# A change to a kernel

A Trainium2 kernel in raw Bass. Each change is traced through the code before it is run; then its result is given, and at the end why.

## The inputs

From the reference program:

~~~python
D_MODEL = 1024
BATCH = 1
SEQ = 256
DEPTH = 2
HEAD_DIM = 64
ROPE_THETA = 10000.0
EPS = 1e-6
F32 = jnp.float32
A_HEADS = 4
MOBA_BLOCK = 256
MOBA_TOPK = 3
MOBA_QCHUNK = 32
B_HEADS = 4
IDX_HEADS = 8
IDX_DIM = 64
DSA_TOPK_MAX = 256
DSA_QCHUNK = 64
C_HEADS = 4
C_VDIM = 2 * HEAD_DIM
DIFF_QCHUNK = 128
N_GROUPS = 4
EXPERTS_PER_GROUP = 8
N_EXPERTS = N_GROUPS * EXPERTS_PER_GROUP
EXPERT_TOPK = 2
D_EXPERT = 512
MOE_BLOCK = 256
A_W = A_HEADS * HEAD_DIM
B_W = B_HEADS * HEAD_DIM
C_QK_W = C_HEADS * HEAD_DIM
C_W = C_HEADS * C_VDIM
IN_SIZES = (A_W, A_W, A_W, B_W, B_W, B_W, IDX_HEADS * IDX_DIM, IDX_DIM, IDX_HEADS,
            C_QK_W, C_QK_W, C_QK_W, C_QK_W, C_W, D_MODEL, D_MODEL, D_MODEL)
D_IN = 3 * A_W + 3 * B_W + IDX_HEADS * IDX_DIM + IDX_DIM + IDX_HEADS + 4 * C_QK_W + C_W + 3 * D_MODEL
kernel_name = 'hybrid_moba_dsa_diffattn_hiermoe'
_drawn_inputs = setup_inputs
def setup_inputs(seed: int = 0) -> dict:
    key = jax.random.key(seed)
    ks = jax.random.split(key, 20)
    def nrm(k, shape, scale):
        return jax.random.normal(k, shape, F32) * scale
    return {
        'x': nrm(ks[0], (BATCH, SEQ, D_MODEL), 1.0),
        'norm_attn': 1.0 + nrm(ks[1], (DEPTH, D_MODEL), 0.02),
        'w_in': nrm(ks[2], (DEPTH, D_MODEL, D_IN), D_MODEL ** -0.5),
        'qk_gain': 1.0 + nrm(ks[3], (DEPTH, 6, HEAD_DIM), 0.02),
        'idx_k_gain': 1.0 + nrm(ks[4], (DEPTH, IDX_DIM), 0.02),
        'diff_lambda': nrm(ks[5], (DEPTH, 4, HEAD_DIM), 0.1),
        'diff_subln_gain': 1.0 + nrm(ks[6], (DEPTH, C_VDIM), 0.02),
        'w_proj_a': nrm(ks[7], (DEPTH, A_W, D_MODEL), A_W ** -0.5),
        'w_proj_b': nrm(ks[8], (DEPTH, B_W, D_MODEL), B_W ** -0.5),
        'w_proj_c': nrm(ks[9], (DEPTH, C_W, D_MODEL), C_W ** -0.5),
        'w_out': nrm(ks[10], (DEPTH, D_MODEL, D_MODEL), D_MODEL ** -0.5),
        'norm_ffn': 1.0 + nrm(ks[11], (DEPTH, D_MODEL), 0.02),
        'w_group': nrm(ks[12], (DEPTH, D_MODEL, N_GROUPS), D_MODEL ** -0.5),
        'b_group': nrm(ks[13], (DEPTH, N_GROUPS), 0.01),
        'w_router': nrm(ks[14], (DEPTH, D_MODEL, N_EXPERTS), D_MODEL ** -0.5),
        'b_router': nrm(ks[15], (DEPTH, N_EXPERTS), 0.01),
        'w_e_gate': nrm(ks[16], (DEPTH, N_EXPERTS, D_MODEL, D_EXPERT), D_MODEL ** -0.5),
        'w_e_up': nrm(ks[17], (DEPTH, N_EXPERTS, D_MODEL, D_EXPERT), D_MODEL ** -0.5),
        'w_e_down': nrm(ks[18], (DEPTH, N_EXPERTS, D_EXPERT, D_MODEL), D_EXPERT ** -0.5),
    }
def setup_inputs(seed=0):
    import zlib
    import numpy as np
    out = dict(_drawn_inputs(seed))
    spreads = {}
    factors = {'b_group': 8.101, 'b_router': 2.94}
    for name, (base, spread) in spreads.items():
        noise = np.random.default_rng([zlib.crc32(name.encode()), seed]).standard_normal(out[name].shape)
        drawn = base * np.exp(spread * noise) if base else spread * noise
        out[name] = jnp.asarray(drawn.astype(out[name].dtype))
    for name, factor in factors.items():
        out[name] = (out[name] * factor).astype(out[name].dtype)
    return out
~~~

## The kernel

This version passes the check below. Parts that the changes do not touch are left out, as marked.

~~~python
from contextlib import ExitStack
import concourse.bass as bass
from concourse import mybir
P = 128
T = 256
NT = T // P
D = 1024
KD = D // P
DEPTH = 2
HD = 64
EPS = 1e-6
SCALE = HD ** -0.5
NHEAD = 4
IDX_HEADS = 8
TOPK = min(256, T // 4)
CV = 2 * HD
# ... lines 17 to 19 left out
FE = 512
KF = FE // P
# ... lines 22 to 28 stand in the diff
QKV = GATES // W
MIX_RING = 4
MIX_SLABS = FULL + 1 + 4
QUARTERS = 4 * MIX_SLABS
QW = KD * W // 4
QBUFS = 4
LEAD = QBUFS - 1
# ... lines 36 to 41 stand in the diff
QA, VA, QB, VB, QI, KI, WI, Q1, K1, VC = 0, 512, 768, 1280, 1536, 2048, 2112, 2120, 2632, 3144
GROUPS = [
# ... lines 44 to 47 left out
    (Q1, 1, 8, 4, 17, 5),
# ... lines 49 to 55 stand in the diff
T_CHUNKS = 13
T_GROUP = [(0, 4), (4, 4), (8, 4), (12, 1), (0, 4), (4, 4)]
MAPS = [("idx", t, T_QI + 2 * g, None) for t in range(NT) for g in range(2)]
# ... lines 59 to 63 left out
UNIT_OF = {}
# ... lines 65 to 67 left out
UNITS = len(UNIT_OF)
V_OF = {"A": VA, "B": VB, "C2": VC}
O_OF = {"A": 0, "B": 256, "C2": 512}
def _order():
    steps = []
    def piece(*chunks):
        steps.extend(("quarter", 4 * s + 2 * half + i) for s, half in chunks for i in range(2))
    def step(*names):
        steps.extend(names)
# ... lines 77 to 80 left out
    piece((3, 0), (3, 1))
    step(("turn", 1))
    piece((4, 0), (4, 1))
# ... lines 84 to 101 stand in the diff
    step(("turn", 5), ("scores", 8))
    piece((10, 0))
    step(("scores", 9))
# ... lines 105 to 115 left out
def trunk(nc, x, norm_attn, w_in, qk_gain, idx_k_gain, diff_lambda, diff_subln_gain, w_proj_a,
          w_proj_b, w_proj_c, w_out, norm_ffn, w_group, b_group, w_router, b_router,
          w_e_gate, w_e_up, w_e_down, c_square, c_rope, c_causal, c_row, c_lam, out):
    F = mybir.dt.float32
    FR = mybir.dt.float32r
# ... lines 121 to 124 left out
    AX = mybir.AxisListType
    ctx = ExitStack()
    with ctx:
        def sb(name, shape, dt=F):
            return ctx.enter_context(nc.sbuf_tensor(name, shape, dt))
        def sem(name):
            return ctx.enter_context(nc.semaphore(name))
        ring = [sb(f"ring{k}", [P, KD * W]) for k in range(MIX_RING)]
        w_hi = nc.alloc_sbuf_tensor_at("w_hi", [P, QBUFS, QW], FR, offset=nc.sbuf_base)
# ... lines 134 to 155 stand in the diff
        causal = sb("causal", [P, NT, T])
        row = sb("row", [P, 72])
        iota64, limits = row[:, 0:64], row[:, 64:67]
        lamc = sb("lamc", [P, DEPTH, 2])
# ... lines 160 to 165 left out
        subln = sb("subln", [P, CV])
        eps = sb("eps", [P, 1])
# ... lines 168 to 170 left out
        hss = sb("hss", [P, NT, NSUM])
        hrt = sb("hrt", [P, NT, NSUM])
        hrs = sb("hrs", [P, NT, NSUM])
        wis = sb("wis", [P, NT, IDX_HEADS])
        m8 = sb("m8", [P, 8])
        mx = sb("mx", [P, 2, NHEAD])
# ... lines 177 to 185 stand in the diff
        lg = sb("lg", [P, NT, NR])
# ... lines 187 to 227 left out
        bank = [ctx.enter_context(nc.psum_tensor(f"bank{b}", [P, 512], F)) for b in range(8)]
# ... lines 229 to 231 left out
        slab_loaded = [sem(f"slab_loaded{k}") for k in range(RING)]
        slab_credit = sem("slab_credit")
# ... lines 234 to 242 left out
        lo_done = sem("lo_done")
        quarter_mm = sem("quarter_mm")
        in_mm = sem("in_mm")
        in_evac = sem("in_evac")
        sums_ready = sem("sums_ready")
        roots_ready = sem("roots_ready")
        rotated = sem("rotated")
        qkT_mm = sem("qkT_mm")
        qkT_act = sem("qkT_act")
        map_mm = sem("map_mm")
        relu_done = sem("relu_done")
# ... lines 254 to 259 left out
        probT_dve = sem("probT_dve")
# ... lines 261 to 266 stand in the diff
        oT_mm = sem("oT_mm")
        oT_hi = sem("oT_hi")
        oT_lo = sem("oT_lo")
        branch_used = sem("branch_used")
        mT_mm = sem("mT_mm")
        mT_hi = sem("mT_hi")
        mT_lo = sem("mT_lo")
# ... lines 274 to 283 left out
        pick_ready = sem("pick_ready")
# ... lines 285 to 308 left out
        def count_of(eng, passes):
            return eng.snap(passes, min_val=0, max_val=4 * DEPTH)
# ... lines 311 to 322 stand in the diff
        @block.sync
        def _(sp):
# ... lines 325 to 331 left out
            with sp.Fori(0, DEPTH) as L:
# ... lines 333 to 347 left out
                w_in_v = w_in[L, :, :].rearrange("(p c) n -> p c n", c=KD)
# ... lines 349 to 355 stand in the diff
                    if n < FULL:
                        sp.dma_start(slab, w_in_v[:, :, W * n:W * n + W]).then_inc(slab_loaded[k], 16)
                    elif n == FULL:
                        sp.dma_start(ring[k][:, 0:KD * TAIL].rearrange("q (c n) -> q c n", c=KD),
                                     w_in_v[:, :, FULL * W:D_IN]).then_inc(slab_loaded[k], 16)
                    elif n < FULL + 3:
                        h = n - FULL - 1
                        for w, a, b in ((w_proj_a, 0, 2), (w_proj_b, 2, 4), (w_proj_c, 4, 8)):
                            sp.dma_start(slab[:, a:b, :],
                                         w[L, :, :].rearrange("(c p) n -> p c n", p=P)[:, :, h * W:h * W + W]).then_inc(slab_loaded[k], 16)
                    else:
# ... lines 367 to 393 stand in the diff
            sp.dma_start(out_view, xres[:, :, :]).then_inc(stored, 16)
            sp.wait_ge(stored, 16)
        @block.tensor
        def _(pe):
# ... lines 398 to 400 left out
            with pe.Fori(0, DEPTH) as L:
# ... lines 402 to 416 left out
                def quarter(n):
# ... lines 418 to 420 left out
                    for t in range(NT):
# ... lines 422 to 425 left out
                        for c in range(2):
                            k = 2 * qc + c
                            mm = parts(bank[t][:, 0:w], n, h_hi[:, k, P * t:P * t + P], h_lo[:, k, P * t:P * t + P],
                                       w * c, w, k == 0, k == KD - 1)
                        if t == 0 and qc == 3:
# ... lines 431 to 438 stand in the diff
                            mm.then_inc(oT_mm, 1)
                turned = [0]
# ... lines 441 to 446 stand in the diff
                            src = ki2[:, t, :] if g == 3 else qkv[:, t, col:col + P]
# ... lines 448 to 456 stand in the diff
                        pe.wait_ge(relu_done, NIDX * L + NIDX)
# ... lines 458 to 502 left out
                def branch_quarter(n):
                    h, qc = (n - BRANCH0) // 4, n % 4
                    r = 3 * h + min(qc, 2)
                    pe.wait_ge(lo_done, QUARTERS * L + n + 1)
# ... lines 507 to 512 stand in the diff
                                       W * c, W, c == 0 and qc < 3, c == 1 and qc != 2)
                    mm.then_inc(quarter_mm, 1)
# ... lines 515 to 521 left out
                def out_quarter(n):
# ... lines 523 to 526 left out
                    for t in range(NT):
                        for h in range(2):
                            mm = parts(bank[4 + 2 * t + h][:, :], n, m_hi[:, t, k, :], m_lo[:, t, k, :], W * h, W, k == 0, k == KD - 1)
                        if t == 0 and k == KD - 1:
# ... lines 531 to 537 stand in the diff
                for n in range(BRANCH0 + 6, OUT0):
                    branch_quarter(n)
                out_quarter(OUT0)
# ... lines 541 to 559 left out
                nc.tensor.matmul(bank[5][:, 2 * NE:3 * NE], ones, chosen[:, 0, :], start=True, stop=False)
# ... lines 561 to 570 stand in the diff
                                                      start=t == 0, stop=t == NT - 1)
                            if c % 4 == 3:
# ... lines 573 to 585 stand in the diff
                            mm = nc.tensor.transpose(bank[6][:, P * t:P * t + P], pickw[:, t, :], ident)
                        mm.then_inc(pickwT_mm, 1)
                        pe.wait_ge(hid_ready, pairs + 1)
                        for c in range(KF):
                            mm = nc.tensor.transpose(bank[4 + c // 2][:, P * (c % 2):P * (c % 2) + P], hid[:, c, :], ident)
# ... lines 591 to 597 stand in the diff
                                pe.wait_ge(pickwT_ready, pairs + 1)
                            for c in range(KF):
                                if h == 0 and c == 2:
# ... lines 601 to 607 stand in the diff
                                        mm.then_inc(slab_credit, 1)
                        for h in range(2):
                            pe.wait_ge((y_act, y_dve)[h], pairs + 1)
                            for t in range(NT):
# ... lines 612 to 617 stand in the diff
            act.sem_inc(in_evac, NT)
            act.wait_ge(consts_in, 96)
            passes = counter(act, "act")
            with act.Fori(0, DEPTH) as L:
                p0 = count_of(act, passes)
                pairs0 = p0 * PAIRS
                def norm(n):
                    for t in range(NT):
                        if n == 1:
                            act.wait_ge(x_mixed, 4 * L + 2 * t + 2)
                        nc.scalar.activation(xs_flat[:, t, :], xres[:, t, :], ACT.Square, accum_out=ssq[:, t:t + 1]).then_inc(squared, 1)
                        act.wait_ge(squared, NT * (NORMS * L + n) + t + 1)
                        nc.scalar.activation(rt[:, t:t + 1], ssq[:, t:t + 1], ACT.Sqrt, bias=eps[:, 0:1], scale=1.0 / D).then_inc(rooted, 1)
                    act.wait_ge(rstd_ready, NORMS * L + n + 1)
                    nc.scalar.activation(xs[:, 0, :, :].rearrange("q c p -> q p c"), xres[:, 0, :].rearrange("q (p c) -> q p c", c=KD),
                                         ACT.Copy, scale=rstd[:, 0:1]).then_inc(xs_act, 1)
                def split_hi(n):
                    wait_mix_slab(act, n // 4, L, pairs0)
                    if n >= QBUFS:
                        act.wait_ge(quarter_mm, QUARTERS * L + n - QBUFS + 1)
# ... lines 638 to 646 stand in the diff
# ... lines 647 to 649 left out
                def chunk_out(s, t):
# ... lines 651 to 655 left out
                    src = bank[t]
                    if (s, t) == (11, 0):
                        wait_apart(act, rotated, NGROUPS * (L + 1))
                    if s < QKV:
                        nc.scalar.activation(qkv[:, t, W * s:W * s + w], src[:, 0:w], ACT.Copy).then_inc(in_evac, 1)
# ... lines 661 to 673 stand in the diff
                def turn(g):
# ... lines 675 to 680 left out
                def scores(m):
# ... lines 682 to 694 left out
                    for h in range(NHEAD):
                        p = sprob[m % 2][h][:, 0:nk]
                        mm = nc.scalar.activation(p, p, ACT.Exp, bias=nb[:, m % 2, h:h + 1],
                                                  scale=SCALE, accum_out=den[:, m % 2, h:h + 1])
                    mm.then_inc(exp_done, 1)
                def values(m):
                    kind, t, _, _ = MAPS[m]
# ... lines 702 to 729 stand in the diff
                act.wait_ge(edif_ready, L + 1)
                nc.scalar.activation(eexp[:, :], edif[:, :], ACT.Exp).then_inc(eexp_ready, 1)
                wait_apart(act, routed, L + 1)
                n_pass = act.value_load(npass[0:1, 0:1], min_val=1, max_val=4)
# ... lines 734 to 740 stand in the diff
                        act.wait_ge(hidT_mm, 2 * pairs + 1)
                        nc.scalar.activation(hidT[:, 0:2, :].rearrange("q c s -> q (c s)"), bank[4][:, 0:2 * P], ACT.Copy).then_inc(hidT_act, 1)
                        act.wait_ge(down_mm, pairs + 1)
# ... lines 744 to 758 left out
        def _(dve):
# ... lines 760 to 767 left out
            dve.sem_inc(x_dve, 1)
            passes = counter(dve, "dve")
            with dve.Fori(0, DEPTH) as L:
                p0 = count_of(dve, passes)
                pairs0 = p0 * PAIRS
                dve.wait_ge(smalls_in, 16 * SMALLS * (L + 1))
                def norm(n, gain):
                    for t in range(NT):
                        dve.wait_ge(rooted, NT * (NORMS * L + n) + t + 1)
                        last = v.reciprocal(rstd[:, t:t + 1], rt[:, t:t + 1])
                    last.then_inc(rstd_ready, 1)
                    dve.drain()
                    v.tensor_scalar(xs[:, 1, :, :].rearrange("q c p -> q p c"), xres[:, 1, :].rearrange("q (p c) -> q p c", c=KD),
                                    rstd[:, 1:2], None, ALU.mult).then_inc(xs_dve, 1)
                    for t in range(NT):
                        for h in range(2):
                            dve.wait_ge(hT_mm, 4 * (NORMS * L + n) + 2 * t + h + 1)
                            src = bank[4 + 2 * t + h][:, :].rearrange("q (c s) -> q c s", c=4)
                            dst = (h_hi, hnT)[n][:, 4 * h:4 * h + 4, P * t:P * t + P]
                            last = v.tensor_tensor(dst, src, gain[:, 4 * h:4 * h + 4].unsqueeze(2).broadcast_to([P, 4, P]), ALU.mult)
                            if n == 0:
                                dve.drain()
                                for c in range(4):
                                    k = 4 * h + c
                                    last = v.scalar_tensor_tensor(out=h_lo[:, k, P * t:P * t + P], in0=src[:, c, :], scalar=gain[:, k:k + 1],
                                                                  in1=h_hi[:, k, P * t:P * t + P].bitcast(F), op0=ALU.mult, op1=ALU.subtract)
                            last.then_inc(hT_ready, 1)
# ... lines 795 to 803 left out
                for n in range(2):
                    v.tensor_tensor_reduce(xs_flat[:, n, 0:HD], dlam[:, 2 * n, :], dlam[:, 2 * n + 1, :], 1.0, 0.0, ALU.mult, ALU.add,
# ... lines 806 to 827 stand in the diff
# ... lines 828 to 843 left out
                    dve.sem_inc(rotated, 1)
                for g in range(4):
# ... lines 846 to 857 stand in the diff
                    dve.wait_ge(relu_done, NIDX * L + m + 1)
                    for h in range(NHEAD):
# ... lines 860 to 867 left out
                def select(t):
                    nk = P * (t + 1)
                    v.tensor_tensor(left[t][:, 0:nk], score[t][:, 0:nk], causal[:, t, 0:nk], ALU.add)
                    dve.drain()
                    for _ in range(TOPK // 8):
                        v.max(m8[:, :], left[t][:, 0:nk])
                        dve.drain()
                        v.match_replace(left[t][:, 0:nk], m8[:, :], left[t][:, 0:nk], TAKEN)
                        dve.drain()
                    v.tensor_scalar(picked[t][:, 0:nk], left[t][:, 0:nk], 2 * NEG, NEG, ALU.is_gt, ALU.mult)
                    dve.drain()
                    v.tensor_tensor(picked[t][:, 0:nk], picked[t][:, 0:nk], causal[:, t, 0:nk], ALU.add)
                    dve.drain()
# ... lines 881 to 899 left out
                def finish(m):
# ... lines 901 to 910 left out
                    sq = pairs_of_heads[m % 2].rearrange("q g (h k) -> q g h k", h=2)[:, :, :, 0:CV]
# ... lines 912 to 930 stand in the diff
                    if kind == "C2":
# ... lines 932 to 946 left out
# ... lines 947 to 969 stand in the diff
                            m = merged[:, t, W * h:W * h + W]
                            last = v.tensor_tensor(m, m, branch[:, t, :], ALU.add)
                    last.then_inc(branch_used, 1)
# ... lines 973 to 981 stand in the diff
                    else:
                        dve.wait_ge(quarter_mm, QUARTERS * (L + 1))
# ... lines 984 to 1060 left out
                with dve.Fori(0, n_pass) as ps:
                    one_hot(0)
                    with dve.Fori(0, PAIRS) as i:
                        pairs = dve.snap((p0 + ps) * PAIRS + i)
                        for h in range(2):
# ... lines 1066 to 1072 stand in the diff
                        dve.wait_ge(hidT_mm, 2 * pairs + 2)
# ... lines 1074 to 1080 stand in the diff
                    dve.drain()
                dve.sem_inc(smalls_free, 1)
# ... lines 1083 to 1110 left out
def kernel(**inputs):
# ... lines 1112 to 1121 left out
    for name, a in arrays.items():
        args.append(nc.dram_tensor(name, a.shape, _mybir.dt.from_np(a.dtype), kind="ExternalInput").ap())
    args.append(nc.dram_tensor("out", (1, T, D), _mybir.dt.float32, kind="ExternalOutput").ap())
# ... lines 1125 to 1127 left out
~~~

## The check

Each version is built for the chip and then run in the instruction-level simulator with its race detector on. The run must end, and the outputs must be finite and agree with the reference within bounds. A version can fail by a data race, a semaphore race, a deadlock, NaN or inf, wrong values, a read of memory that it has not written, or a refusal by the build. The simulator fills memory that was never written with NaN and refuses most reads of bytes that still belong to an earlier tile.

## Change 1, to the kernel above

~~~diff
--- before.py
+++ after.py
@@ -22,7 +22,7 @@
 NR = NG + NE
 D_IN = 6728
 GATES = D_IN - 3 * D
-RING = 6
+RING = 8
 W = 512
 FULL = D_IN // W
 TAIL = D_IN - FULL * W
@@ -36,6 +36,10 @@
 BRANCH0 = 4 * (FULL + 1)
 OUT0 = BRANCH0 + 8
 PAIRS = NE // 2
+PAIR_SLABS = 6
+BODY = 4
+BODIES = PAIRS // BODY
+ROUNDS = BODY * PAIR_SLABS // RING
 SLOTS = 64
 NEG = -1e30
 TAKEN = -3e38
@@ -49,7 +53,7 @@
     (K1, 1, 8, 5, 25, 6),
 ]
 NGROUPS = len(GROUPS)
-NORMED = [g for g, group in enumerate(GROUPS) if group[4] is not None]
+ROOTS = [0, 1, 3, 4]
 NSUM = 33
 NSETS = 8
 T_QA, T_KA, T_QB, T_KB, T_QI, T_KI, T_Q1, T_Q2, T_K1, T_K2 = 0, 2, 4, 6, 8, 12, 0, 2, 4, 6
@@ -84,18 +88,18 @@
     step(("turn", 2), ("roots", 3))
     piece((5, 0))
     step(("turn", 3), ("scores", 0), ("scores", 1), ("scores", 2), ("scores", 3))
-    piece((5, 1), (6, 0))
-    step(("scores", 4))
-    piece((6, 1))
+    piece((5, 1))
+    step(("lambda",), ("scores", 4))
+    piece((6, 0))
     step(("values", 4), ("scores", 5))
-    piece((7, 0))
+    piece((6, 1), (7, 0))
     step(("values", 5), ("scores", 6))
     piece((7, 1))
     step(("values", 6), ("scores", 7))
     piece((8, 0))
-    step(("values", 7), ("roots", 4))
+    step(("values", 7))
     piece((8, 1))
-    step(("roots", 5))
+    step(("roots", 4))
     piece((9, 0))
     step(("turn", 4))
     piece((9, 1))
@@ -134,22 +138,26 @@
         ring.append(sb("ring4", [P, KD * W]))
         w_lo = nc.alloc_sbuf_tensor_at("w_lo", [P, QBUFS, QW], FR, offset=nc.sbuf_base)
         ring.append(sb("ring5", [P, KD * W]))
+        ring.append(nc.alloc_sbuf_tensor_at("ring6", [P, KD * W], F, offset=nc.sbuf_base))
+        h_hi = sb("h_hi", [P, KD, T], FR)
+        h_lo = sb("h_lo", [P, KD, T], FR)
+        SPARE = NT * GATES - KD * W
+        ring.append(nc.alloc_sbuf_tensor_at("ring7", [P, KD * W], F, offset=nc.sbuf_base + 4 * SPARE))
         qkv = sb("qkv", [P, NT, GATES])
         gates = sb("gates", [P, NT, 3 * D])
         xres = sb("xres", [P, NT, D])
         m_lo = nc.alloc_sbuf_tensor_at("m_lo", [P, NT, KD, P], FR, offset=nc.sbuf_base)
         xs = sb("xs", [P, NT, KD, P])
         xs_flat = xs[:, :, :, :].rearrange("q t c p -> q t (c p)")
-        h_hi = sb("h_hi", [P, KD, T], FR)
-        h_lo = sb("h_lo", [P, KD, T], FR)
         m_hi = nc.alloc_sbuf_tensor_at("m_hi", [P, NT, KD, P], FR, offset=nc.sbuf_base)
         qkT = sb("qkT", [P, T_CHUNKS, T])
         gcos = gates[:, :, 2048:2560].rearrange("q t (g d) -> q t g d", g=NSETS)
         gsin = gates[:, :, 2560:3072].rearrange("q t (g d) -> q t g d", g=NSETS)
         gain_b = gates[:, 1, 1600:1600 + 7 * HD].rearrange("q (g d) -> q g d", g=7)
-        merged = qkv[:, :, 0:D]
-        branch = qkv[:, :, D:D + W]
-        hnT = qkv[:, 0, 3 * W:3 * W + KD * T].rearrange("q (c t) -> q c t", c=KD)
+        qkv_flat = qkv[:, :, :].rearrange("q t n -> q (t n)")
+        merged = qkv_flat[:, 0:2 * D].rearrange("q (t n) -> q t n", t=NT)
+        branch = qkv_flat[:, 2 * D:2 * D + 2 * W].rearrange("q (t n) -> q t n", t=NT)
+        hnT = qkv_flat[:, 0:KD * T].rearrange("q (c t) -> q c t", c=KD)
         square = sb("square", [P, 3, P])
         ident, tri, ones = square[:, 0, :], square[:, 1, :], square[:, 2, :]
         rope = sb("rope", [P, 2, NT, HD])
@@ -177,9 +185,9 @@
         nb = sb("nb", [P, 2, NHEAD])
         den = sb("den", [P, 2, NHEAD])
         rden = sb("rden", [P, 2, NHEAD])
-        oss = sb("oss", [P, NHEAD])
-        ort = sb("ort", [P, NHEAD])
-        ors = sb("ors", [P, NHEAD])
+        oss = sb("oss", [P, NT, NHEAD])
+        ort = sb("ort", [P, NT, NHEAD])
+        ors = sb("ors", [P, NT, NHEAD])
         ldot = sb("ldot", [P, 2])
         lexp = sb("lexp", [P, 2])
         nlam = sb("nlam", [P, 1])
@@ -261,6 +269,7 @@
         pv_mm = sem("pv_mm")
         o_ready = sem("o_ready")
         oss_ready = sem("oss_ready")
+        heads_ready = sem("heads_ready")
         ort_ready = sem("ort_ready")
         ldot_ready = sem("ldot_ready")
         lexp_ready = sem("lexp_ready")
@@ -311,12 +320,14 @@
         def wait_apart(eng, signal, value):
             eng.wait_ge(signal, value)
             eng.sem_inc(past_wait, 1)
-        MIX_LOADS = (6, 6, 5, 5, 0, 0)
+        MIX_LOADS = (5, 5, 6, 6, 0, 0, 0, 0)
         def slot_of(n):
-            return (n + 2) % MIX_RING
+            return n % MIX_RING
+        def pair_slab(j, k):
+            return (PAIR_SLABS * j + k) % RING, (PAIR_SLABS * j + k) // RING
         def wait_mix_slab(eng, n, L, pairs0):
             eng.wait_ge(slab_loaded[slot_of(n)],
-                        16 * (MIX_LOADS[slot_of(n)] * L + pairs0 + n // MIX_RING + 1 + (2 if n >= FULL + 1 and slot_of(n) < 2 else 0)))
+                        16 * (MIX_LOADS[slot_of(n)] * L + pairs0 + n // MIX_RING + 1 + (2 if n // 2 == (FULL + 1) // 2 else 0)))
         def score_bank(m):
             return 6 if m in (1, 3) else 2
         block = ctx.enter_context(nc.Block())
@@ -349,7 +360,7 @@
                 for n in range(MIX_SLABS):
                     k = slot_of(n)
                     if n < MIX_RING:
-                        sp.wait_ge(slab_credit, 6 * pairs0 + k + 1)
+                        sp.wait_ge(slab_credit, PAIR_SLABS * pairs0 + k + 1)
                     else:
                         sp.wait_ge(lo_done, QUARTERS * L + 4 * (n - MIX_RING + 1))
                     slab = ring[k][:, :].rearrange("q (c n) -> q c n", c=KD)
@@ -367,27 +378,30 @@
                         h = n - FULL - 3
                         sp.dma_start(ring[k][:, :].rearrange("q (c n) -> q c n", c=4),
                                      w_out[L, D // 2 * h:D // 2 * h + D // 2, :].rearrange("(c p) n -> p c n", p=P)).then_inc(slab_loaded[k], 16)
-                def load_expert(k, i):
+                def load_expert(pair, j, k):
                     w = (w_e_gate, w_e_up, w_e_down)[k // 2]
-                    sp.dma_start(ring[k][:, :], w[L, 2 * i + k % 2, :, :].rearrange("(p c) n -> p (c n)", p=P)).then_inc(slab_loaded[k], 16)
-                def load_pair(pairs, i):
-                    for k in range(RING):
-                        sp.wait_ge(slab_credit, 6 * pairs + k + 1)
-                        load_expert(k, i)
-                for k in range(MIX_RING):
-                    sp.wait_ge(lo_done, QUARTERS * L + 4 * (MIX_SLABS - MIX_RING + k + 1))
-                    load_expert(k, 0)
-                for k in range(MIX_RING, RING):
-                    sp.wait_ge(quarter_mm, QUARTERS * (L + 1))
-                    load_expert(k, 0)
-                with sp.Fori(1, PAIRS) as i:
-                    load_pair(pairs0 + i, i)
+                    slot = pair_slab(j, k)[0]
+                    sp.dma_start(ring[slot][:, :], w[L, 2 * pair + k % 2, :, :].rearrange("(p c) n -> p (c n)", p=P)).then_inc(slab_loaded[slot], 16)
+                def load_body(pairs, b, first=0):
+                    for n in range(first, BODY * PAIR_SLABS):
+                        sp.wait_ge(slab_credit, PAIR_SLABS * (pairs + BODY * b) + n + 1)
+                        load_expert(BODY * b + n // PAIR_SLABS, n // PAIR_SLABS, n % PAIR_SLABS)
+                for slot, signal, value in ((7, oT_mm, 4 * (L + 1)),
+                                            (2, lo_done, QUARTERS * L + OUT0 - 4), (3, lo_done, QUARTERS * L + OUT0),
+                                            (6, quarter_mm, QUARTERS * L + OUT0),
+                                            (0, lo_done, QUARTERS * L + OUT0 + 4), (1, lo_done, QUARTERS * (L + 1)),
+                                            (4, quarter_mm, QUARTERS * (L + 1)), (5, quarter_mm, QUARTERS * (L + 1))):
+                    wait_apart(sp, signal, value)
+                    load_expert(slot // PAIR_SLABS, slot // PAIR_SLABS, slot % PAIR_SLABS)
+                load_body(pairs0, 0, RING)
+                with sp.Fori(1, BODIES) as b:
+                    load_body(pairs0, b)
                 wait_apart(sp, routed, L + 1)
                 n = sp.value_load(npass[0:1, 0:1], min_val=1, max_val=4)
                 with sp.If(n > 1):
                     with sp.Fori(1, n) as more:
-                        with sp.Fori(0, PAIRS) as i:
-                            load_pair(pairs0 + more * PAIRS + i, i)
+                        with sp.Fori(0, BODIES) as b:
+                            load_body(pairs0 + more * PAIRS, b)
                 sp.reg_add(passes, passes, n)
             sp.wait_ge(x_act, DEPTH)
             sp.wait_ge(x_dve, DEPTH + 1)
@@ -431,8 +445,8 @@
                             mm.then_inc(in_mm, 1)
                     mm.then_inc(quarter_mm, 1)
                 def heads():
-                    pe.wait_ge(o_ready, UNITS * (L + 1))
-                    for t in range(NT):
+                    for t in range(NT):
+                        pe.wait_ge(heads_ready, NT * L + t + 1)
                         for h in range(2):
                             for j in range(4):
                                 mm = nc.tensor.transpose(bank[4 + 2 * t + h][:, P * j:P * j + P], xs[:, t, 4 * h + j, :], ident)
@@ -441,6 +455,8 @@
                 def turn(g):
                     pe.wait_ge(rotated, NGROUPS * L + g + 1)
                     k0, nk = T_GROUP[g]
+                    if turned[0]:
+                        pe.wait_ge(qkT_act, (NGROUPS * NT) * L + turned[0])
                     for t in range(NT):
                         for j in range(nk):
                             col = GROUPS[g][0] + P * j
@@ -448,9 +464,9 @@
                             mm = nc.tensor.transpose(bank[4 + t][:, P * j:P * j + P], src, ident)
                         mm.then_inc(qkT_mm, 1)
                     turned[0] += NT
-                    pe.wait_ge(qkT_act, NGROUPS * NT * L + turned[0])
                 def scores(m):
                     kind, t, tq, tk = MAPS[m]
+                    pe.wait_ge(qkT_act, NGROUPS * NT * L + turned[0])
                     if 2 <= m < NIDX:
                         pe.wait_ge(relu_done, NIDX * L + m - 1)
                     elif m == NIDX:
@@ -507,6 +523,8 @@
                     if r >= 2 and qc < 3:
                         pe.wait_ge(branch_used, 6 * L + r - 1)
                     for t in range(NT):
+                        if n == BRANCH0:
+                            pe.wait_ge(oT_lo, 4 * L + 2 * t + 2)
                         for c in range(2):
                             k = 2 * qc + c
                             mm = parts(bank[2 * (r % 2) + t][:, :], n, h_hi[:, k, P * t:P * t + P], h_lo[:, k, P * t:P * t + P],
@@ -531,7 +549,6 @@
                             mm.then_inc(out_mm, 1)
                     mm.then_inc(quarter_mm, 1)
                 pe.wait_ge(in_evac, NT * ((FULL + 1) * (L + 1)) + NT)
-                pe.wait_ge(oT_lo, 4 * (L + 1))
                 for n in range(BRANCH0, BRANCH0 + 6):
                     branch_quarter(n)
                 turn_merged(0)
@@ -561,10 +578,13 @@
                 nc.tensor.matmul(bank[5][:, 2 * NE:3 * NE], ones, chosen[:, 1, :], start=False, stop=True).then_inc(rank_mm, 1)
                 wait_apart(pe, routed, L + 1)
                 n_pass = pe.value_load(npass[0:1, 0:1], min_val=1, max_val=4)
-                with pe.Fori(0, n_pass) as ps:
-                    with pe.Fori(0, PAIRS) as i:
-                        pairs = pe.snap((p0 + ps) * PAIRS + i)
-                        pe.wait_ge(pick_ready, (p0 + ps) * (PAIRS + 1) + i + 1)
+                def pair_steps(ps, b, j, pairs):
+                        def loaded(k):
+                            slot, times = pair_slab(j, k)
+                            pe.wait_ge(slab_loaded[slot], 16 * (MIX_LOADS[slot] * (L + 1) + ROUNDS * (BODIES * (p0 + ps) + b) + times + 1))
+                        def slab(k):
+                            return ring[pair_slab(j, k)[0]]
+                        pe.wait_ge(pick_ready, (p0 + ps) * (PAIRS + 1) + BODY * b + j + 1)
                         for c in range(KD):
                             for t in range(NT):
                                 mm = nc.tensor.matmul(bank[6 + c // 4][:, P * (c % 4):P * (c % 4) + P], xs[:, t, c, :], pick[:, t, :],
@@ -573,13 +593,13 @@
                                 mm.then_inc(gather_mm, 1)
                         for m in range(2):
                             for k in (2 * m, 2 * m + 1):
-                                pe.wait_ge(slab_loaded[k], 16 * (MIX_LOADS[k] * (L + 1) + pairs + 1))
+                                loaded(k)
                             for c in range(KD):
                                 if m == 0 and c % 4 == 0:
                                     pe.wait_ge(xgT_ready, 2 * pairs + c // 4 + 1)
                                 for e in range(2):
                                     mm = nc.tensor.matmul(bank[4 + m][SLOTS * e:SLOTS * e + SLOTS, :], xgT[:, c, SLOTS * e:SLOTS * e + SLOTS],
-                                                          ring[2 * m + e][:, W * c:W * c + W], start=c == 0, stop=c == KD - 1)
+                                                          slab(2 * m + e)[:, W * c:W * c + W], start=c == 0, stop=c == KD - 1)
                                     if c == KD - 1:
                                         mm.then_inc(slab_credit, 1)
                         for t in range(NT):
@@ -591,7 +611,7 @@
                             if c % 2 == 1:
                                 mm.then_inc(hidT_mm, 1)
                         for k in (4, 5):
-                            pe.wait_ge(slab_loaded[k], 16 * (pairs + 1))
+                            loaded(k)
                         pe.wait_ge(hidT_act, pairs + 1)
                         for h in range(2):
                             if h == 1:
@@ -601,7 +621,7 @@
                                     pe.wait_ge(hidT_dve, pairs + 1)
                                 for e in range(2):
                                     mm = nc.tensor.matmul(bank[7 - h][SLOTS * e:SLOTS * e + SLOTS, :], hidT[:, c, SLOTS * e:SLOTS * e + SLOTS],
-                                                          ring[4 + e][:, D * c + W * h:D * c + W * h + W], start=c == 0, stop=c == KF - 1)
+                                                          slab(4 + e)[:, D * c + W * h:D * c + W * h + W], start=c == 0, stop=c == KF - 1)
                                     if c == KF - 1 and h == 0 and e == 1:
                                         mm.then_inc(down_mm, 1)
                                     if c == KF - 1 and h == 1:
@@ -612,6 +632,10 @@
                                 mm = nc.tensor.matmul(bank[2 * t + h][:, :], pickwT[:, t, :], ysb[:, W * h:W * h + W],
                                                       start=False, stop=True, skip_group_check=True)
                         mm.then_inc(combined, 1)
+                with pe.Fori(0, n_pass) as ps:
+                    with pe.Fori(0, BODIES) as b:
+                        for j in range(BODY):
+                            pair_steps(ps, b, j, pe.snap((p0 + ps) * PAIRS + BODY * b + j))
                 pe.reg_add(passes, passes, n_pass)
         @block.scalar
         def _(act):
@@ -638,9 +662,9 @@
                     w = QW if n // 4 != FULL else 2 * TAIL
                     nc.scalar.activation(w_hi[:, n % QBUFS, 0:w], ring[slot_of(n // 4)][:, w * (n % 4):w * (n % 4) + w], ACT.Copy).then_inc(hi_done, 1)
                 act.wait_ge(x_dve, L + 1)
+                norm(0)
                 for n in range(LEAD):
                     split_hi(n)
-                norm(0)
                 def quarter(n):
                     if n + LEAD < QUARTERS:
                         split_hi(n + LEAD)
@@ -661,13 +685,13 @@
                     elif s == QKV:
                         v = GATES - QKV * W
                         nc.scalar.activation(qkv[:, t, W * s:GATES], src[:, 0:v], ACT.Copy)
-                        nc.scalar.activation(gates[:, t, 0:W - v], src[:, v:W], ACT.Sigmoid).then_inc(in_evac, 1)
+                        nc.scalar.activation(gates[:, t, 0:W - v], src[:, v:W], ACT.Tanh, scale=0.5).then_inc(in_evac, 1)
                     else:
-                        nc.scalar.activation(gates[:, t, W * s - GATES:W * s - GATES + w], src[:, 0:w], ACT.Sigmoid).then_inc(in_evac, 1)
+                        nc.scalar.activation(gates[:, t, W * s - GATES:W * s - GATES + w], src[:, 0:w], ACT.Tanh, scale=0.5).then_inc(in_evac, 1)
                 def roots(g):
                     _, sets, per, _, h0, _ = GROUPS[g]
-                    nh = sets * per
-                    act.wait_ge(sums_ready, len(NORMED) * L + NORMED.index(g) + 1)
+                    nh = sets * per if g < 4 else NSUM - h0
+                    act.wait_ge(sums_ready, len(ROOTS) * L + ROOTS.index(g) + 1)
                     nc.scalar.activation(hrt[:, :, h0:h0 + nh], hss[:, :, h0:h0 + nh], ACT.Sqrt,
                                          bias=eps[:, 0:1], scale=1.0 / HD).then_inc(roots_ready, 1)
                 turned = [0]
@@ -702,28 +726,31 @@
                     u = UNIT_OF[m]
                     act.wait_ge(probT_mm, 9 * L + (3 * u) // 2 + 1)
                     nc.scalar.activation(probT[u][:, 0, :, :].rearrange("q h t -> q (h t)"), bank[4][:, :], ACT.Copy).then_inc(probT_act, 1)
-                    if kind == "C2":
-                        act.wait_ge(oss_ready, 2 * L + t + 1)
-                        nc.scalar.activation(ort[:, :], oss[:, :], ACT.Sqrt, bias=eps[:, 0:1], scale=1.0 / CV).then_inc(ort_ready, 1)
+                    if (kind, t) == ("C2", NT - 1):
+                        act.wait_ge(oss_ready, NT * (L + 1))
+                        nc.scalar.activation(ort[:, :, :], oss[:, :, :], ACT.Sqrt, bias=eps[:, 0:1], scale=1.0 / CV).then_inc(ort_ready, 1)
                 def heads():
                     pass
-                act.wait_ge(ldot_ready, L + 1)
-                nc.scalar.activation(lexp[:, :], ldot[:, :], ACT.Exp).then_inc(lexp_ready, 1)
+                def exp_lambda():
+                    act.wait_ge(ldot_ready, L + 1)
+                    nc.scalar.activation(lexp[:, :], ldot[:, :], ACT.Exp).then_inc(lexp_ready, 1)
                 for what, *which in ORDER:
-                    {"quarter": quarter, "roots": roots, "turn": turn, "scores": scores, "values": values, "heads": heads}[what](*which)
-                def out_hi(signal_in, value, dst, src, signal_out):
+                    {"quarter": quarter, "roots": roots, "turn": turn, "scores": scores, "values": values, "lambda": exp_lambda, "heads": heads}[what](*which)
+                def out_hi(signal_in, value, dst, src, scale, signal_out):
                     act.wait_ge(signal_in, value)
-                    nc.scalar.activation(dst, src[:, :].rearrange("q (j s) -> q j s", j=4), ACT.Copy).then_inc(signal_out, 1)
+                    nc.scalar.activation(dst, src[:, :].rearrange("q (j s) -> q j s", j=4), ACT.Copy, scale=scale).then_inc(signal_out, 1)
                 for t in range(NT):
+                    if t == 1:
+                        split_hi(BRANCH0 + LEAD)
                     for h in range(2):
-                        out_hi(oT_mm, 4 * L + 2 * t + h + 1, h_hi[:, 4 * h:4 * h + 4, P * t:P * t + P], bank[4 + 2 * t + h], oT_hi)
+                        out_hi(oT_mm, 4 * L + 2 * t + h + 1, h_hi[:, 4 * h:4 * h + 4, P * t:P * t + P], bank[4 + 2 * t + h], 1.0, oT_hi)
                 for n in range(BRANCH0, QUARTERS):
-                    if n + LEAD < QUARTERS:
+                    if BRANCH0 < n < QUARTERS - LEAD:
                         split_hi(n + LEAD)
                     if n in (BRANCH0 + 5, OUT0 + 1):
                         h = (n - BRANCH0) // 8
                         for t in range(NT):
-                            out_hi(mT_mm, 4 * L + 2 * h + t + 1, m_hi[:, t, 4 * h:4 * h + 4, :], bank[(6, 0)[h] + t], mT_hi)
+                            out_hi(mT_mm, 4 * L + 2 * h + t + 1, m_hi[:, t, 4 * h:4 * h + 4, :], bank[(6, 0)[h] + t], 0.5, mT_hi)
                 norm(1)
                 act.wait_ge(gsub_ready, L + 1)
                 nc.scalar.activation(gexp[:, :, :], gsub[:, :, :], ACT.Exp).then_inc(gexp_ready, 1)
@@ -734,7 +761,7 @@
                 with act.Fori(0, n_pass) as ps:
                     with act.Fori(0, PAIRS) as i:
                         pairs = act.snap((p0 + ps) * PAIRS + i)
-                        act.wait_ge(slab_credit, 6 * (pairs0 + ps * PAIRS + i) + RING + 2)
+                        act.wait_ge(slab_credit, PAIR_SLABS * pairs + RING + 2)
                         nc.scalar.activation(sg, bank[4][:, :], ACT.Silu).then_inc(silu_done, 1)
                         act.wait_ge(pickwT_mm, pairs + 1)
                         nc.scalar.activation(pickwT.rearrange("q t s -> q (t s)"), bank[6][:, 0:T], ACT.Copy).then_inc(pickwT_ready, 1)
@@ -806,22 +833,32 @@
                                            ldot[:, n:n + 1])
                 dve.drain()
                 dve.sem_inc(ldot_ready, 1)
+                def sum_squares(g):
+                    col, sets, per, _, h0, _ = GROUPS[g]
+                    nh = sets * per
+                    w = HD * nh
+                    for t in range(NT):
+                        v.tensor_tensor(xs_flat[:, t, W:W + w], qkv[:, t, col:col + w], qkv[:, t, col:col + w], ALU.mult)
+                    dve.drain()
+                    for t in range(NT):
+                        v.tensor_reduce(hss[:, t, h0:h0 + nh], xs_flat[:, t, W:W + w].rearrange("q (h d) -> q h d", h=nh), AX.X, ALU.add)
+                    dve.drain()
                 def rotate(g):
                     col, sets, per, set0, h0, last = GROUPS[g]
                     nh = sets * per
                     w = HD * nh
                     wait_apart(dve, in_evac, NT * ((FULL + 1) * L + last + 1) + NT)
                     if h0 is not None:
-                        for t in range(NT):
-                            v.tensor_tensor(xs_flat[:, t, W:W + w], qkv[:, t, col:col + w], qkv[:, t, col:col + w], ALU.mult)
-                        dve.drain()
-                        for t in range(NT):
-                            v.tensor_reduce(hss[:, t, h0:h0 + nh], xs_flat[:, t, W:W + w].rearrange("q (h d) -> q h d", h=nh), AX.X, ALU.add)
-                        dve.drain()
-                        dve.sem_inc(sums_ready, 1)
-                        dve.wait_ge(roots_ready, len(NORMED) * L + NORMED.index(g) + 1)
-                        v.reciprocal(hrs[:, :, h0:h0 + nh], hrt[:, :, h0:h0 + nh])
-                        dve.drain()
+                        if g != 5:
+                            sum_squares(g)
+                            if g == 4:
+                                wait_apart(dve, in_evac, NT * ((FULL + 1) * L + GROUPS[5][5] + 1) + NT)
+                                sum_squares(5)
+                            dve.sem_inc(sums_ready, 1)
+                            nr = nh if g < 4 else NSUM - h0
+                            dve.wait_ge(roots_ready, len(ROOTS) * L + ROOTS.index(g) + 1)
+                            v.reciprocal(hrs[:, :, h0:h0 + nr], hrt[:, :, h0:h0 + nr])
+                            dve.drain()
                         for t in range(NT):
                             q = qkv[:, t, col:col + w].rearrange("q (h d) -> q h d", h=nh)
                             v.tensor_tensor(q, q, hrs[:, t, h0:h0 + nh].unsqueeze(2).broadcast_to([P, nh, HD]), ALU.mult)
@@ -846,12 +883,6 @@
                     rotate(g)
                 for t in range(NT):
                     v.tensor_scalar(wis[:, t, :], qkv[:, t, WI:WI + IDX_HEADS], IDX_HEADS ** -0.5, None, ALU.mult)
-                dve.wait_ge(lexp_ready, L + 1)
-                v.tensor_tensor(nlam[:, :], lexp[:, 1:2], lexp[:, 0:1], ALU.subtract)
-                dve.drain()
-                v.tensor_tensor(nlam[:, :], nlam[:, :], lamc[:, bass.ds(L, 1), 0:1].rearrange("q a b -> q (a b)"), ALU.subtract)
-                v.tensor_tensor(subln[:, :], subln[:, :], lamc[:, bass.ds(L, 1), 1:2].rearrange("q a b -> q (a b)").broadcast_to([P, CV]), ALU.mult)
-                dve.drain()
                 for m in range(NIDX):
                     _, t, _, _ = MAPS[m]
                     nk = P * (t + 1)
@@ -912,19 +943,21 @@
                     dst4 = dst.rearrange("q (g h) d -> q g h d", g=2)
                     v.tensor_tensor(sq, dst4, dst4, ALU.mult)
                     dve.drain()
-                    v.tensor_reduce(oss[:, :].rearrange("q (g h) -> q g h", g=2), sq, AX.X, ALU.add).then_inc(oss_ready, 1)
-                    dve.wait_ge(ort_ready, 2 * L + t + 1)
-                    v.reciprocal(ors[:, :], ort[:, :])
-                    dve.drain()
-                    v.tensor_tensor(dst, dst, ors[:, :].unsqueeze(2).broadcast_to([P, NHEAD, CV]), ALU.mult)
-                    dve.drain()
+                    v.tensor_reduce(oss[:, t, :].rearrange("q (g h) -> q g h", g=2), sq, AX.X, ALU.add).then_inc(oss_ready, 1)
                     v.tensor_tensor(dst, dst, subln[:, :].unsqueeze(1).broadcast_to([P, NHEAD, CV]), ALU.mult).then_inc(o_ready, 1)
-                for t in range(NT):
-                    select(t)
+                    if t == NT - 1:
+                        dve.wait_ge(ort_ready, L + 1)
+                        v.reciprocal(ors[:, :, :], ort[:, :, :])
+                        dve.drain()
+                        for t2 in range(NT):
+                            dst = xs_flat[:, t2, 512:1024].rearrange("q (h d) -> q h d", h=NHEAD)
+                            v.tensor_tensor(dst, dst, ors[:, t2, :].unsqueeze(2).broadcast_to([P, NHEAD, CV]), ALU.mult).then_inc(heads_ready, 1)
                 mask(NIDX)
                 for m in range(NIDX, len(MAPS)):
                     kind, t, _, _ = MAPS[m]
                     nk = P * (t + 1)
+                    if kind == "A":
+                        select(t)
                     dve.wait_ge(exp_done, SOFT * L + m - NIDX + 1)
                     v.reciprocal(rden[:, m % 2, :], den[:, m % 2, :])
                     dve.drain()
@@ -947,23 +980,30 @@
                     if m + 1 < len(MAPS):
                         dve.drain()
                         if MAPS[m + 1][0] == "C1" and MAPS[m][0] == "B":
+                            dve.wait_ge(lexp_ready, L + 1)
+                            v.tensor_tensor(nlam[:, :], lexp[:, 1:2], lexp[:, 0:1], ALU.subtract)
+                            dve.drain()
+                            v.tensor_tensor(nlam[:, :], nlam[:, :], lamc[:, bass.ds(L, 1), 0:1].rearrange("q a b -> q (a b)"), ALU.subtract)
+                            v.tensor_tensor(subln[:, :], subln[:, :], lamc[:, bass.ds(L, 1), 1:2].rearrange("q a b -> q (a b)").broadcast_to([P, CV]), ALU.mult)
+                            dve.drain()
                             rotate(4)
                             rotate(5)
                         mask(m + 1)
-                def out_lo(signal_in, value, dst, hi, src, signal_out):
+                def out_lo(signal_in, value, dst, hi, src, scale, signal_out):
                     dve.wait_ge(signal_in, value)
-                    v.tensor_tensor(dst, src[:, :].rearrange("q (j s) -> q j s", j=4), hi.bitcast(F), ALU.subtract).then_inc(signal_out, 1)
+                    v.scalar_tensor_tensor(out=dst, in0=src[:, :].rearrange("q (j s) -> q j s", j=4), scalar=scale, in1=hi.bitcast(F),
+                                           op0=ALU.mult, op1=ALU.subtract).then_inc(signal_out, 1)
                 for t in range(NT):
                     for h in range(2):
                         out_lo(oT_hi, 4 * L + 2 * t + h + 1, h_lo[:, 4 * h:4 * h + 4, P * t:P * t + P],
-                               h_hi[:, 4 * h:4 * h + 4, P * t:P * t + P], bank[4 + 2 * t + h], oT_lo)
+                               h_hi[:, 4 * h:4 * h + 4, P * t:P * t + P], bank[4 + 2 * t + h], 1.0, oT_lo)
                 for r in range(6):
                     h, b = r // 3, r % 3
                     dve.wait_ge(quarter_mm, QUARTERS * L + BRANCH0 + 4 * h + (1, 2, 4)[b])
                     for t in range(NT):
                         gate = gates[:, t, D * b + W * h:D * b + W * h + W]
-                        last = v.tensor_tensor(merged[:, t, W * h:W * h + W] if b == 0 else branch[:, t, :],
-                                               bank[2 * (r % 2) + t][:, :], gate, ALU.mult)
+                        last = v.scalar_tensor_tensor(out=merged[:, t, W * h:W * h + W] if b == 0 else branch[:, t, :],
+                                                      in0=gate, scalar=1.0, in1=bank[2 * (r % 2) + t][:, :], op0=ALU.add, op1=ALU.mult)
                     if b > 0:
                         dve.drain()
                         for t in range(NT):
@@ -973,9 +1013,9 @@
                     dve.drain()
                     if r == 3:
                         for t in range(NT):
-                            out_lo(mT_hi, 4 * L + t + 1, m_lo[:, t, 0:4, :], m_hi[:, t, 0:4, :], bank[6 + t], mT_lo)
+                            out_lo(mT_hi, 4 * L + t + 1, m_lo[:, t, 0:4, :], m_hi[:, t, 0:4, :], bank[6 + t], 0.5, mT_lo)
                 for t in range(NT):
-                    out_lo(mT_hi, 4 * L + 2 + t + 1, m_lo[:, t, 4:8, :], m_hi[:, t, 4:8, :], bank[t], mT_lo)
+                    out_lo(mT_hi, 4 * L + 2 + t + 1, m_lo[:, t, 4:8, :], m_hi[:, t, 4:8, :], bank[t], 0.5, mT_lo)
                 for t in range(NT):
                     if t == 0:
                         dve.wait_ge(out_mm, L + 1)
@@ -1066,7 +1106,7 @@
                             dve.wait_ge(gather_mm, 2 * pairs + h + 1)
                             v.tensor_tensor(xgT[:, 4 * h:4 * h + 4, :], bank[6 + h][:, :].rearrange("q (c s) -> q c s", c=4),
                                             g_ffn[:, 4 * h:4 * h + 4].unsqueeze(2).broadcast_to([P, 4, P]), ALU.mult).then_inc(xgT_ready, 1)
-                        dve.wait_ge(slab_credit, 6 * (pairs0 + ps * PAIRS + i) + RING + 4)
+                        dve.wait_ge(slab_credit, PAIR_SLABS * pairs + RING + 4)
                         dve.wait_ge(silu_done, pairs + 1)
                         v.tensor_tensor(hid.rearrange("q c p -> q p c"), sg.rearrange("q (p c) -> q p c", c=KF),
                                         bank[5][:, :].rearrange("q (p c) -> q p c", c=KF), ALU.mult).then_inc(hid_ready, 1)
@@ -1074,7 +1114,7 @@
                         v.tensor_copy(hidT[:, 2:4, :].rearrange("q c s -> q (c s)"), bank[5][:, 0:2 * P]).then_inc(hidT_dve, 1)
                         dve.wait_ge(pickwT_mm, pairs + 1)
                         one_hot(2 * i + 2)
-                        dve.wait_ge(slab_credit, 6 * (pairs0 + ps * PAIRS + i) + RING + 6)
+                        dve.wait_ge(slab_credit, PAIR_SLABS * pairs + RING + 6)
                         v.tensor_copy(ysb[:, W:D], bank[6][:, :]).then_inc(y_dve, 1)
                     dve.drain()
                     v.tensor_scalar(rank[:, :, 0:NE], rank[:, :, 0:NE], float(SLOTS), None, ALU.subtract)
~~~

### Trace

1. The hunks, in order.
- Constants: `RING` 6 to 8, plus `PAIR_SLABS = 6`, `BODY = 4`, `BODIES = 4`, `ROUNDS = 3`; `ROOTS = [0,1,3,4]` replaces `NORMED`.
- `_order`: adds `("lambda",)`, drops `("roots", 5)`, moves pieces.
- SBUF: `ring6` aliases `h_hi`/`h_lo`; `ring7` aliases `qkv` from `4 * SPARE`; `merged`, `branch` and `hnT` move inside `qkv`.
- `oss`, `ort`, `ors` gain a t axis; new semaphore `heads_ready`.
- `MIX_LOADS`, `slot_of`, `pair_slab`, `wait_mix_slab`.
- sync: `load_expert`, `load_body`, an eight-slot prefetch.
- tensor: `heads`, `turn`, `scores` and `branch_quarter` waits; `pair_steps`.
- scalar: `norm(0)` before the splits, Tanh gates, batched `roots` and `ort`, `exp_lambda`, `out_hi` scale, an earlier `split_hi`.
- vector: `sum_squares`, moved lambda and `select`, subln order, `out_lo` scale, gating by `scalar_tensor_tensor`, new credit waits.

2. Slot counts. FULL = 6728 // 512 = 13, TAIL = 72, MIX_SLABS = 18. With `n % 4`, slots 0 and 1 hold n = 0,4,8,12,16 and 1,5,9,13,17; slots 2 and 3 hold 2,6,10,14 and 3,7,11,15. The projection slabs n = 14 and 15 (`n < FULL + 3`) make three DMAs each. Slot 2 therefore receives 3+3 = 6, slot 3 6, slots 0 and 1 five each. `MIX_LOADS = (5, 5, 6, 6, 0...)` agrees. The `+2` applies when `n // 2 == 7`, that is n = 14, 15: n//4+1+2 = 6. n = 16 gives 4+1 = 5 on slot 0. The counts match.

3. `wait_mix_slab` also adds `pairs0`. Loads per slot per pass: 16 pairs × 6 = 96 slabs over 8 slots = 12, but pairs0 = 16·p0 for p0 passes. Does `16 * (MIX_LOADS * L + pairs0 + ...)` still fit? In layer 0, pairs0 = 0. In layer 1 with one pass in layer 0, p0 = 1 and pairs0 = 16. Slot 0 has received 5 mix loads and 12 expert loads (ROUNDS × BODIES = 12), 17 in all; the first mix slab of layer 1 is the 18th. The wait for n = 0 asks for 5 + 16 + 0 + 1 = 22 loads.
The caller prints `wait_mix_slab(act, n // 4, L, pairs0)` and `pairs0 = p0 * PAIRS`, where `p0 = count_of(act, passes)`. The question is whether p0 counts passes: `sp.reg_add(passes, passes, n)` with n the number of passes, and `count_of` bounds it by `4 * DEPTH`, so it does. The expert loads per slot must be recounted before closing.

4. Recount. `pair_slab(j,k) = ((6j+k) % 8, (6j+k)//8)`: a body covers 24 slabs, three per slot. Four bodies cover 16 pairs. The prefetch loads slots 0..7 as slabs 0..7 of body 0, and `load_body(pairs0, 0, RING)` does slabs 8..23, then bodies 1..3 do 24 each. Total 96, so 12 per slot. The tensor side agrees: `MIX_LOADS[slot] * (L + 1) + ROUNDS * (BODIES * (p0 + ps) + b) + times + 1`, with 12 per pass. So two formulas in the same file assume 12 and 16 per pass for the same semaphore. In the old code each slot was loaded once per pair, 16 per pass, so `pairs0` was right there.

5. Is the semaphore raised elsewhere to 22? `slab_loaded[k]` increments appear in the mix loads and in `load_expert`. In layer 1 slot 0 receives at most five mix loads before layer 1's experts: 17 + 5 = 22. The load n = 0 makes 18; n = 4 on slot 0 needs `lo_done >= QUARTERS * L + 4 * (n - MIX_RING + 1)`, that is 72 + 4, four low splits of slab 0 in layer 1. Those follow the scalar's `split_hi`, since `lo_done` belongs to the low half of each quarter. ACT waits for 22·16 = 352 with the count at 18·16 = 288. sp cannot post n = 4 because slab 0 is not split. That would stop layer 1.

6. Do the left-out lines change this? Lines 325 to 331 and 333 to 347 are omitted, among them possibly the definition of sp's `pairs0`. The sp credit wait `PAIR_SLABS * pairs0 + k + 1` uses pairs0 as pairs: credit per pair is four gate/up plus two down increments, 6, so after one pass 96 credits, plus the RING initial ones. With pairs0 = 16 that is 96 + k + 1, needing eight initial credits minus nothing; sp's pairs0 is therefore pairs, consistent with `act`'s `pairs0 = p0 * PAIRS`, which is printed. `slab_loaded` could gain only if another omitted line increments it; no printed line suggests one. The wait in `wait_mix_slab` is printed in full.

7. If layer 0 took more passes, say 2: loads 24, wait 32, a larger gap. The gap is never zero for p0 ≥ 1, and `min_val=1` holds on `npass`. For n = 2 on slot 2: the wait is 6 + 16 + 1 = 23 against 6 + 12 + 1 = 19 loaded. Every slot of the mix ring is short by four.

8. Can the missing four come from anything later? For slot 0 the only further sources are n = 4, 8, 12, 16, all gated on `lo_done`, and layer 1's experts, gated on `lo_done, QUARTERS * L + OUT0 + 4`; sp is in order, and it blocks at n = 4 first.

9. Does layer 0 reach that point? Its prefetch waits: slot 7 on `oT_mm >= 4`, the PE transposes of heads, after which `qkv` chunks were read. `ring7` starts at 4·SPARE bytes: SPARE = 2·3656 − 4096 = 3216 floats, while `merged` and `branch` end at 2048 + 1024 = 3072, and `hnT` at 2048. They stay below. `heads` waits on `heads_ready`, 2 per layer, raised after the subln and `ors` multiplies; `dst` in `finish` is ordered against the second multiply by `ort_ready`'s path plus the intervening `dve.drain()`. `ring6` (4096 floats) covers `h_hi` and `h_lo` (2048 each), loaded after `quarter_mm >= QUARTERS * L + OUT0`, all branch quarters, and `hnT` no longer lies there. No stop before layer 1.

10. Rest of the diff. Gates: tanh(x/2) + 1 is twice the sigmoid, and the 0.5 in `out_hi` and `out_lo` restores it. `scalar_tensor_tensor` has one PSUM tensor input (`bank`) with `gate` in SBUF, legal. `roots(4)` covers groups 4 and 5: h0 = 17, NSUM − 17 = 16 heads. Subln scaling commutes with `ors`, and `oss` is reduced before it. The credit waits `PAIR_SLABS * pairs + RING + 2` count 8 initial credits; where those are posted is left out.

11. Weighing: SBUF growth is small in the printed lines, since both new rings alias existing tensors. The certain fault is the wait of step 5: at layer 1's first `split_hi(0)` ACT asks `slab_loaded[0]` for 352 while it can reach only 288, and the vector, tensor and sync engines wait behind it. It is reached on every schedule, though only after layer 0. The forecast is a deadlock.

Verdict before the run: it deadlocks (chance of passing: 6 in 100).

### Result

The version failed with a data race.

~~~text
RaceCondition: Single-core race (core 0)
READ(wis) without proper synchronization with prior op WRITE(wis) which is DVE instruction #97, but this READ is only synchronized with DVE instructions through #96.
Prior Instruction I-4240 : DVE TensorScalarPtr out=[dt.float32@wis_set:[[16, 128], [1, 8]]] in=[dt.float32@qkv_set+2112:[[7312, 128], [1, 8]], 0.3535533905932738] op0=AluOpType.mult reverse0=False op1=AluOpType.bypass reverse1=False apply_transpose=False is_tensor_scalar_addr=False is_scalar_tensor_tensor=False is_tensor_tensor_scan=False negate_second_output=False 
Current Instruction I-4243 : DVE TensorScalarPtr wait:S[relu_done]>=R[DVE_tmp_4123] out=[dt.float32@qkv_set+1536:[[7312, 128], [1, 128]]] in=[dt.float32@qkv_set:[[7312, 128], [1, 128]], dt.float32@wis_set:[[16, 128], [1, 1]]] op0=AluOpType.mult reverse0=False op1=AluOpType.bypass reverse1=False apply_transpose=False is_tensor_scalar_addr=False is_scalar_tensor_tensor=False is_tensor_tensor_scan=False negate_second_output=False 
  Fi
~~~

## Trying a fix

The message, cut at "Fi", names DVE write #97 (I-4240), the t = 0 `wis` write with input `qkv+2112`, `WI`. I-4243, with `relu_done` in its wait, reads `wis` in the first index map while synchronized only through #96. `relu_done` orders DVE behind ACT, not behind its own write. The change removed the lambda and `subln` lines there, with both their drains; either drain had covered `wis`. One drain after both writes serves every index map. Other printed moves keep a drain: `ors` before the final multiply, `nlam` after its update. Separately, `wait_mix_slab` still adds `pairs0`, 16 loads per pass, where `ROUNDS * BODIES` is 12. Layer 1, slot 0 asks 5 + 16 + 1 = 22 against 18. Scaling `pairs0` by 12 semaphore counts mends every caller.

~~~diff
--- before.py
+++ after.py
@@ -328,5 +328,6 @@
         def wait_mix_slab(eng, n, L, pairs0):
             eng.wait_ge(slab_loaded[slot_of(n)],
-                        16 * (MIX_LOADS[slot_of(n)] * L + pairs0 + n // MIX_RING + 1 + (2 if n // 2 == (FULL + 1) // 2 else 0)))
+                        16 * (MIX_LOADS[slot_of(n)] * L + n // MIX_RING + 1 + (2 if n // 2 == (FULL + 1) // 2 else 0))
+                        + 16 * PAIR_SLABS // RING * pairs0)
         def score_bank(m):
             return 6 if m in (1, 3) else 2
@@ -884,4 +885,5 @@
                 for t in range(NT):
                     v.tensor_scalar(wis[:, t, :], qkv[:, t, WI:WI + IDX_HEADS], IDX_HEADS ** -0.5, None, ALU.mult)
+                dve.drain()
                 for m in range(NIDX):
                     _, t, _, _ = MAPS[m]
~~~

The drain completes both `wis` writes before any index map reads them, so the reported pair is ordered. In layer 1 after one pass, `wait_mix_slab` now asks for 5 + 12 + 1 = 18 loads on slot 0 and 6 + 12 + 1 = 19 on slot 2, exactly what arrives. No space is added. The risk is a race hidden by the first one, in the moved `select` or the storage under `ring6` and `ring7`, whose other users may stand in left-out lines. Chance of passing: 68 in 100.

The patched version passed the check.

The run confirms that the drain and the scaled `wait_mix_slab` together pass the check; neither was tried alone, and the patched version was not run on a chip. The drain cures the race. "Scaling `pairs0` by 12 semaphore counts mends every caller" is partly a guess: the one printed caller is `split_hi`. The printed lines show no other place to mend.

## Why change 1 failed

The deciding rule is the message's: queue order alone does not order a VectorE read after an earlier VectorE write. The Trainium skill (VectorE) agrees, having measured stale [P, 1] scalars. It also measured that one intervening DVE op removes the staleness, and the t = 1 `wis` write stands between, so harm on a chip is unclear and not run. Before the change, the drains of the lambda block protected the read.

The trace in hindsight. Step 1 wrote "moved lambda" and step 10, "Rest of the diff", never visited the hunk that deletes the block after the `wis` loop. No list was made of the waits and drains leaving with it.

Steps 3 to 8 reached a real second fault. It follows from the printed code, but no run showed it: it lies after layer 0, where the race comes first. The patched version removes it with `16 * PAIR_SLABS // RING * pairs0`. Step 11 ranked it first without checking the earlier VectorE order.

Step 9 is also wrong that `hnT` "no longer lies there" for `ring6`: `hnT` was a view of `qkv` before and after, never of `h_hi` or `h_lo`. Its closing "No stop before layer 1." weighed blocking waits, aliases and one VectorE order, that of `dst` in `finish`, not the `wis` pair; the race ends the checked run before the wait of step 5 is reached. Step 6 is wrong that the credit wait of the first mix loads needs eight initial credits: `k` is below `MIX_RING`, so 96 + k + 1 needs at most four beyond the 96.

To carry over. When a block of VectorE instructions is moved, list the `drain()` calls that leave with it, and check whether a neighbouring write and a following same-engine read, such as a per-partition scalar, relied on one of them.
